# A change to a kernel

A Trainium2 kernel in Tile. Each change is traced through the code before it is run; then its result is given, and at the end why.

## The inputs

From the reference program:

~~~python
D_MODEL = 1024
BATCH = 1
SEQ = 2048
DEPTH = 1
MIX_WIDTH = D_MODEL
SB_WIDTH = D_MODEL // 2
SB_HEADS = 8
SB_HEAD_DIM = SB_WIDTH // SB_HEADS
POOL_WIDTH = MIX_WIDTH - SB_WIDTH
POOL_WINDOWS = (2, 4, 8, 16)
POOL_GROUPS = len(POOL_WINDOWS)
POOL_GROUP_DIM = POOL_WIDTH // POOL_GROUPS
IN_WIDTH = 3 * SB_WIDTH + POOL_WIDTH
D_FF = -(-8 * D_MODEL // (3 * 256)) * 256
Q_BLOCK = 128
N_MOD = 6
EPS = 1e-6
kernel_name = "hybrid_stickbreak_pool_block"
_drawn_inputs = setup_inputs
def setup_inputs(seed: int = 0) -> dict:
    key = jax.random.key(seed)
    ks = jax.random.split(key, 16)
    f32 = jnp.float32
    def nrm(k, shape, fan_in):
        return jax.random.normal(k, shape, f32) * fan_in ** -0.5
    def gain(k):
        return 1.0 + 0.05 * jax.random.normal(k, (DEPTH, D_MODEL), f32)
    return {
        "x": jax.random.normal(ks[0], (BATCH, SEQ, D_MODEL), f32),
        "c": jax.random.normal(ks[1], (BATCH, D_MODEL), f32),
        "w_cond": nrm(ks[2], (DEPTH, D_MODEL, N_MOD * D_MODEL), D_MODEL),
        "b_cond": 0.01 * jax.random.normal(ks[3], (DEPTH, N_MOD * D_MODEL), f32),
        "g_mix_pre": gain(ks[4]),
        "g_mix_post": gain(ks[5]),
        "w_in": nrm(ks[6], (DEPTH, D_MODEL, IN_WIDTH), D_MODEL),
        "w_pool": nrm(ks[7], (DEPTH, POOL_GROUPS, POOL_GROUP_DIM, POOL_GROUP_DIM), POOL_GROUP_DIM),
        "pool_scale": 1.0 + 0.1 * jax.random.normal(ks[8], (DEPTH, POOL_WIDTH), f32),
        "w_out": nrm(ks[9], (DEPTH, MIX_WIDTH, D_MODEL), MIX_WIDTH),
        "g_ffn_pre": gain(ks[10]),
        "g_ffn_post": gain(ks[11]),
        "w_gate": nrm(ks[12], (DEPTH, D_MODEL, D_FF), D_MODEL),
        "w_up": nrm(ks[13], (DEPTH, D_MODEL, D_FF), D_MODEL),
        "w_down": nrm(ks[14], (DEPTH, D_FF, D_MODEL), D_FF),
    }
def setup_inputs(seed=0):
    import zlib
    import numpy as np
    out = dict(_drawn_inputs(seed))
    spreads = {}
    factors = {'b_cond': 3.724}
    for name, (base, spread) in spreads.items():
        noise = np.random.default_rng([zlib.crc32(name.encode()), seed]).standard_normal(out[name].shape)
        drawn = base * np.exp(spread * noise) if base else spread * noise
        out[name] = __import__('jax').numpy.asarray(drawn.astype(out[name].dtype))
    for name, factor in factors.items():
        out[name] = (out[name] * factor).astype(out[name].dtype)
    return out
~~~

## The kernel

This version passes the check below. Parts that the changes do not touch are left out, as marked.

~~~python
import itertools
from contextlib import ExitStack
import concourse.bass as bass
import concourse.tile as tile
from concourse import mybir
from concourse.masks import make_identity
from concourse._compat import with_exitstack
F32 = mybir.dt.float32
F32R = mybir.dt.float32r
AF = mybir.ActivationFunctionType
ALU = mybir.AluOpType
ET = mybir.EngineType
PSUM = bass.MemoryType.PSUM
DRAM = bass.MemoryType.DRAM
P = 128
S = 2048
D = 1024
KC = D // P
HK = KC // 2
HEADS = 8
DH = 64
SBW = 512
NG = 4
DFF = 2816
NF = DFF // P
TB = 512
NTB = S // TB
NT = S // P
EPS = 1e-6
NEG = -1e30
LAG = 2
OFF = 7
# ... lines 33 to 38 stand in the diff
@with_exitstack
def block_kernel(ctx, tc, x, c, w_cond, b_cond, g_mix_pre, g_mix_post, w_in, w_pool,
                 pool_scale, w_out, g_ffn_pre, g_ffn_post, w_gate, w_up, w_down, out):
    nc = tc.nc
    xf = x[0]
    of = out[0]
    w_cond, w_in, w_out = w_cond[0], w_in[0], w_out[0]
    w_gate, w_up, w_down = w_gate[0], w_up[0], w_down[0]
    w_pool = w_pool[0]
    def raw(ap):
        return ap.bitcast(F32)
    def split(hi, lo, src, low=nc.vector):
        nc.scalar.copy(hi, src)
        low.tensor_tensor(lo, src, raw(hi), ALU.subtract)
    def rows(w):
        return w.rearrange("(kc p) n -> p kc n", p=P)
    def mm3(ps, terms, first=True, last=True):
        n = len(terms)
        for i, ((lh, ll), (rh, rl)) in enumerate(terms):
            nc.tensor.matmul(ps, lh, rh, start=first and i == 0, stop=False)
            nc.tensor.matmul(ps, lh, rl, start=False, stop=False)
            nc.tensor.matmul(ps, ll, rh, start=False, stop=last and i == n - 1)
    def open_pool(stack, name, bufs=1, side=None):
# ... lines 62 to 72 left out
    x1d = [dt(f"x1d{i}", [P, D]) for i in range(NT)]
    h2d = [dt(f"h2d{i}", [P, KC, P]) for i in range(NT)]
    ga = [{n: dt(f"ga{sb}{n}", [P, NF // 2, TB]) for n in ("a11", "a12", "s1", "s2", "s3", "s4", "a22")} for sb in range(2)]
# ... lines 76 to 78 left out
    wod = [dt(f"wod{k}", [2, P, D]) for k in range(KC)]
    gmd = dt("gmd", [P, D])
    gfd = dt("gfd", [P, D])
# ... lines 82 to 85 left out
    mods = {n: const.tile([P, KC], F32, tag=n, name=n) for n in ("am", "bm", "af", "bf")}
# ... lines 87 to 89 left out
    def rstd_of(pool, ss, name):
        v = pool.tile([P, 1], F32, tag="rs_v", bufs=2, name=f"{name}_v")
        nc.vector.tensor_scalar(v, ss, 1.0 / D, EPS, ALU.mult, ALU.add)
# ... lines 93 to 95 left out
    def modulated_t(pool, new_ps, xs, a, b, name):
        for half in range(2):
# ... lines 98 to 101 left out
            h32 = ft("tr", f"{name}_h{half}", (P, 4, P)) if pool is fx else pool.tile([P, 4, P], F32, tag="h32", bufs=4, name=f"{name}_h{half}")
            for j in range(4):
                kc = 4 * half + j
                if half:
                    nc.scalar.activation(h32[:, j, :], pt[:, j * P:(j + 1) * P], AF.Identity,
                                         bias=b[:, kc:kc + 1], scale=a[:, kc:kc + 1])
                else:
                    nc.vector.tensor_scalar(h32[:, j, :], pt[:, j * P:(j + 1) * P],
                                            a[:, kc:kc + 1], b[:, kc:kc + 1], ALU.mult, ALU.add)
            yield slice(4 * half, 4 * half + 4), h32
# ... lines 112 to 118 left out
    def psum(tag, bufs, name):
        return psp.tile([P, TB], F32, tag=tag, bufs=bufs, name=name)
    turn = [0]
    def mm_ps(name, alone=False):
        turn[0] += 1
        return z_ps(name) if turn[0] % 2 and not alone else mm_only(name)
    def bank_cycle(*tags):
        tags = itertools.cycle(tags)
        return lambda name: psum(next(tags), 1, name)
    z_ps, t_ps, av_ps, mm_only = bank_cycle("z0", "z1", "z2"), bank_cycle("w0", "w1"), bank_cycle("a0", "a1"), bank_cycle("mm")
    ident_r = c1.tile([P, P], F32R, tag="ident_r", name="ident_r")
    nc.vector.tensor_copy(ident_r, ident)
    ones = c1.tile([P, P], F32, tag="ones", name="ones")
    nc.vector.memset(ones, 1.0)
    one = ones[:, 0:1]
    ones_r = c1.tile([P, P], F32R, tag="ones_r", name="ones_r")
    nc.vector.tensor_copy(ones_r, ones)
# ... lines 136 to 145 left out
    cs = c1.tile([P, KC], F32, tag="cs", name="cs")
# ... lines 147 to 155 left out
    cond = open_pool(condst, "cond", bufs=2, side="right")
    ht = {}
    lows = []
    c_sb = cond.tile([P, KC], F32, tag="c", bufs=1, name="c_sb")
    nc.sync.dma_start(c_sb, c[0].rearrange("(p kc) -> p kc", p=P))
    vrows = cond.tile([P, P], F32, tag="vrows", bufs=1, name="vrows")
# ... lines 162 to 165 left out
    nc.scalar.activation(cs, c_sb, AF.Sigmoid)
    nc.vector.tensor_tensor(cs, cs, c_sb, ALU.mult)
# ... lines 168 to 171 left out
    def cond_load(part, kc, wc):
        nc.sync.dma_start(wc, wc_rows[:, kc, part * D:(part + 1) * D])
        return wc
    def cond_step(acc, kc, wc):
        if kc == 0:
            nc.vector.tensor_scalar_mul(acc, wc, cs[:, 0:1])
        else:
            nc.vector.scalar_tensor_tensor(acc, wc, cs[:, kc:kc + 1], acc, ALU.mult, ALU.add)
    def new_wc(name):
        return cond.tile([P, D], F32, tag="wc", bufs=4, name=name)
    def new_acc(part):
        return cond.tile([P, D], F32, tag="acc", bufs=2, name=f"acc{part}")
    def column_part(acc, part, dst):
        ps = t_ps(f"cp{part}")
        for kc in range(KC):
            nc.tensor.matmul(ps[:, kc:kc + 1], acc[:, kc * P:(kc + 1) * P], ones[:, 0:1],
                             start=True, stop=True)
        nc.vector.tensor_tensor(dst, ps[:, 0:KC], colv[:, part * KC:(part + 1) * KC], ALU.add)
    def plus_one_times(dst, g0):
        nc.vector.scalar_tensor_tensor(dst, dst, 1.0, colv[:, g0:g0 + KC], ALU.add, ALU.mult)
    def gate_part(acc, part, g_post, dst):
        hi, lo = (tokp.tile([P, D], F32R, tag=tag, name=f"gs{part}{tag}") for tag in ("xt", "xs"))
        split(hi, lo, acc)
        g = spare[:, 2 + part // 5]
        nc.sync.dma_start(g, g_post.partition_broadcast(P))
        for _ in range(4):
            yield
        for half in range(2):
            cols = slice(half * TB, (half + 1) * TB)
            ps = z_ps(f"gp{part}_{half}")
            nc.tensor.matmul(ps, ones_r, hi[:, cols], start=True, stop=False)
            nc.tensor.matmul(ps, ones_r, lo[:, cols], start=False, stop=True)
# ... lines 204 to 215 stand in the diff
                nc.scalar.mul(wc, wc, cs[:, kc:kc + 1])
                other = wc if kc == 6 else other
                if kc == 7:
                    nc.gpsimd.tensor_tensor(wc, wc, other, ALU.add)
                    last_sum[part] = wc
            if kc == 0 and part in (2, 5):
                nc.vector.tensor_tensor(acc[0:1, :], acc[0:1, :], b, ALU.add)
            yield
    def cond_end(part, acc):
        yield
        yield
        nc.vector.tensor_tensor(acc, acc, last_sum.pop(part), ALU.add)
        for _ in range(1 if part in (2, 5) else 4):
            yield
        if part in (2, 5):
            yield from gate_part(acc, part, *((g_mix_post, gmd) if part == 2 else (g_ffn_post, gfd)))
        else:
            column_part(acc, part, mods["bf" if part == 3 else "af"])
            if part == 4:
                plus_one_times(mods["af"], 56)
    def rest_of_cond():
        end = iter(())
        for part in (2, 3, 4, 5):
            acc = new_acc(part)
            for _ in cond_sums(part, acc):
                next(end, None)
                yield
            for _ in end:
                pass
            end = cond_end(part, acc)
        for _ in end:
            yield
    def normed_rows(tb, j, xs=None):
        t0 = tb * TB + j * P
        xt = tokp.tile([P, D], F32, tag="xt", name=f"xt{tb}_{j}")
        ss = tokp.tile([P, 1], F32, tag="ss", name=f"ss{tb}_{j}")
        if xs is None:
            xs = tokp.tile([P, D], F32, tag="xs", name=f"xs{tb}_{j}")
# ... lines 254 to 259 left out
        if tb == 1:
            return lambda: nc.scalar.mul(xs, xt, r) if j % 2 else nc.vector.tensor_scalar_mul(xs, xt, r)
        nc.vector.tensor_scalar_mul(xs, xt, r)
        return xs
    def tokens(tb, k, cols=slice(0, TB)):
        if tb == 1:
            both = ht[1][k // HK]
            return both[:, 0, k % HK, cols], both[:, 1, k % HK, cols]
        return ht[tb][0][:, k, cols], ht[tb][1][:, k, cols]
    def new_tokens(tb):
        pool = {0: ha, 2: hb, 3: ha}[tb]
        ht[tb] = (pool.tile([P, KC, TB], F32R, tag="hi", name=f"hth{tb}"),
                  pool.tile([P, KC, TB], F32R, tag="lo", name=f"htl{tb}"))
    def put_tokens(tb, j, xs):
        hi, lo = ht[tb]
        cols = slice(j * P, (j + 1) * P)
        for kcs, h32 in modulated_t(tokp, t_ps, xs, mods["am"], mods["bm"], f"x{tb}_{j}"):
            eng = nc.gpsimd if kcs.start == 0 else nc.vector
            def low(h=hi[:, kcs, cols], l=lo[:, kcs, cols], src=h32, eng=eng):
                nc.scalar.copy(h, src)
                eng.tensor_tensor(l, src, raw(h), ALU.subtract)
            lows.append(low)
            if len(lows) > 1:
                lows.pop(0)()
            yield
        if j == 3:
            lows.pop(0)()
# ... lines 287 to 294 left out
    def store_qk(tb, ps, dst, name):
        pool, tag, bufs = (tokp, "e", 2) if tb < 2 else (wst, "e", 1)
        both = pool.tile([P, 2, TB], F32R, tag=tag, bufs=bufs, name=f"{name}_{tb}")
        split(both[:, 0], both[:, 1], ps)
        nc.sync.dma_start(dst[tb].rearrange("l p t -> p l t"), raw(both))
    def pool_ops(tb, ps, g):
# ... lines 301 to 305 left out
        def take():
            if m is None:
                nc.scalar.copy(u[:, 16:], ps)
            else:
                nc.scalar.mul(u[:, 16:], ps, 1.0 / win)
                nc.scalar.copy(m, ps)
            if tb == 2:
                nc.scalar.mul(u[:, 0:16], halo[g], 1.0 / win)
# ... lines 314 to 316 left out
        yield take
        prev, step, ahead, n = u, 1, 1, 0
        while step < win:
            cur = up.tile([P, 16 + TB], F32, tag=f"us{n % 2}", name=f"us{g}_{tb}_{step}")
            yield lambda: (nc.gpsimd if attending else nc.vector).tensor_tensor(cur[:, ahead:], prev[:, ahead:],
                                                  prev[:, ahead - step:16 + TB - step], ALU.add)
            prev, step, ahead, n = cur, 2 * step, ahead + 2 * step, n + 1
        if m is None:
            m = up.tile([P, TB], F32, tag="um", name=f"um{g}_{tb}")
        def mean():
            if tb > 1:
                nc.gpsimd.tensor_tensor(m, prev[:, 16:], m, ALU.subtract)
                nc.sync.dma_start(mtd[tb][4 + g], m)
                return
            nc.vector.scalar_tensor_tensor(m, prev[:, 16:], 1.0 / win, u[:, 16:], ALU.mult, ALU.subtract)
            if tb == 0:
                first = up.tile([P, 16], F32, tag="uf", name=f"uf{g}")
                nc.vector.tensor_tensor(first[:, 0:win], prev[:, 16:16 + win], rcnt[:, 0:win], ALU.mult)
                nc.vector.tensor_tensor(m[:, 0:win], first[:, 0:win], u[:, 16:16 + win], ALU.subtract)
# ... lines 336 to 339 left out
    def run_small():
        if urgent:
            urgent.pop(0)()
        elif small:
            op = next(small[0], None)
            if op is None:
                small.pop(0)
# ... lines 347 to 350 left out
    def chunk_load(chunk, th, pair=None):
        kind, m = chunk
        nm = f"w{kind}{m}_{th}"
        w32 = wst.tile([P, KC, P], F32, tag="w32", name=f"{nm}_32")
        n0 = base[kind] + m * P
        nc.sync.dma_start(w32, rows(w_in)[:, :, n0:n0 + P])
        return (w32, *(pair or (wsp.tile([P, KC, P], F32R, tag="wh", name=f"{nm}_h"),
                                wsp.tile([P, KC, P], F32R, tag="wl", name=f"{nm}_l"))))
    def chunk_split(c, part):
        ks = slice(2 * part, 2 * part + 2)
        split(c[1][:, ks, :], c[2][:, ks, :], c[0][:, ks, :], nc.gpsimd)
    def pieces(th, chunks, tasks, loaded):
        loaded = dict(enumerate(loaded))
        todo = {}
        for n in {n: 0 for n, _ in tasks if n not in loaded}:
            at = KC * [n for n, _ in tasks].index(n)
            todo.setdefault(at + LOAD_AT[th], []).append((n, None))
            for part in range(4):
                todo.setdefault(at + SPLIT_AT[th][part], []).append((n, part))
        for at in sorted(at for at in todo if at < 0):
            for n, part in todo[at]:
                loaded[n] = chunk_load(chunks[n], th)
        for i, (n, tb) in enumerate(tasks):
            kind, m = chunks[n]
            ps = mm_ps(f"{kind}{m}_{tb}", attending)
            for k in range(KC):
                if k == 0 and th and todo.get(KC * i, [(0, 0)])[0][1] is None:
                    loaded[todo[KC * i][0][0]] = chunk_load(chunks[todo[KC * i][0][0]], th)
                    todo[KC * i].pop(0)
                w = loaded[n]
                mm3(ps, [((w[1][:, k, :], w[2][:, k, :]), tokens(tb, k))],
                    first=k == 0, last=k == KC - 1)
                for c, part in todo.get(KC * i + k, ()):
                    if part is None:
                        loaded[c] = chunk_load(chunks[c], th)
                    else:
                        chunk_split(loaded[c], part)
# ... lines 388 to 393 left out
    def take_chunk(chunk, tb, ps):
        kind, m = chunk
        if kind == "u":
            ops = pool_ops(tb, ps, m)
            urgent.append(next(ops))
            small.append(ops)
        else:
            urgent.append(lambda: store_qk(tb, ps, (qd if kind == "q" else kd)[m], f"{kind}{m}"))
    def v_pieces(wvs, pool):
        for tb in (1, 0, 2, 3):
            for j in range(4):
                ps = mm_ps(f"v{tb}_{j}")
                cols = slice(j * P, (j + 1) * P)
                for k in range(KC):
                    mm3(ps, [(tokens(tb, k, cols), (wvs[0][:, k, :], wvs[1][:, k, :]))],
                        first=k == 0, last=k == KC - 1)
                    if k == KC - 1:
                        urgent.append(lambda a=(tb, j, ps, pool): store_v(*a))
                    run_small()
                    yield
    def store_v(tb, j, ps, pool):
        ve = tokp.tile([P, HEADS, 2, DH], F32R, tag="e", bufs=2, name=f"ve{tb}_{j}")
        split(ve[:, :, 0, :], ve[:, :, 1, :], ps.rearrange("p (h d) -> p h d", d=DH))
        nc.sync.dma_start(vd[tb][j * P:(j + 1) * P], raw(ve.rearrange("p h l d -> p h (l d)")))
    def drain_small():
        while small or urgent:
            run_small()
    def weave(main, sides):
        done = [0] * len(sides)
        for n, _ in enumerate(main):
            for i, (ops, first, every) in enumerate(sides):
                if n >= first + done[i] * every:
                    done[i] += 1
                    next(ops, None)
        for ops, _, _ in sides:
            for _ in ops:
                pass
    chunks = [("q", 0), ("k", 0), ("q", 1), ("u", 0), ("k", 1), ("u", 1), ("q", 2), ("u", 2), ("k", 2),
              ("u", 3), ("q", 3), ("k", 3)]
    early = [hb.tile([P, 4, D], F32, tag=tag, name=f"early_{tag}") for tag in ("hi", "lo")]
    for g in range(NG):
        nc.gpsimd.memset(halo[g], 0.0)
    new_tokens(0)
    turned = hc.tile([P, KC, TB], F32, tag="hi", name="turned")
    wcs = hc.tile([P, 4, 2, TB], F32, tag="lo", name="wcs")
    loaded = []
    def row_load(tb, j):
        t0 = tb * TB + j * P
        nc.sync.dma_start(early[tb][:, j, :], xf[t0:t0 + P, :])
        return early[tb][:, j, :]
    ready = [row_load(0, j) for j in range(4)]
# ... lines 445 to 453 stand in the diff
            pt = t_ps(f"x0_{j}_pt{half}")
            for k in range(4):
                nc.tensor.transpose(pt[:, k * P:(k + 1) * P], ready[j][:, (4 * half + k) * P:(4 * half + k + 1) * P], ident)
            dst = turned[:, 4 * half:4 * half + 4, j * P:(j + 1) * P]
            src = pt.rearrange("p (k t) -> p k t", t=P)
            if half:
                nc.scalar.copy(dst, src)
            else:
                nc.vector.tensor_copy(dst, src)
    def sums_load(half, pair):
        two = wcs[:, pair]
        nc.sync.dma_start(two, wc_rows[:, 2 * pair:2 * pair + 2, halves[half]])
        wc = cond.tile([P, 2, TB], F32, tag="wc", bufs=4, name=f"wc1_{half}_{pair}")
        nc.sync.dma_start(wc, wc_rows[:, 2 * pair:2 * pair + 2, D + half * TB:D + (half + 1) * TB])
        return two, wc
    def sums_step(half, pair, two, wc):
# ... lines 470 to 498 stand in the diff
        nc.vector.scalar_tensor_tensor(am, am, 1.0, colv[:, 48 + 4 * half:52 + 4 * half], ALU.add, ALU.mult)
    def modulate(tb, kc, src):
        hi, lo = tokens(tb, kc)
        a, b = mods["am"][:, kc:kc + 1], mods["bm"][:, kc:kc + 1]
# ... lines 503 to 509 stand in the diff
    def turn1(kc):
        pt = t_ps(f"x1_{kc}")
        for j in range(4):
            nc.tensor.transpose(pt[:, j * P:(j + 1) * P], early1[j][:, kc * P:(kc + 1) * P], ident)
        modulate(1, kc, pt)
    first_ps = {}
    first_banks = {(0, 0): mm_only, (0, 1): av_ps, (1, 1): av_ps}
    def first_products(n, tb, *ks):
# ... lines 518 to 525 stand in the diff
    for pair in range(4):
        turn_rows(pair)
        sums_step(0, pair, *coming[pair])
    loaded += [chunk_load(chunks[n], 0) for n in range(2)]
    early1 = [row_load(1, j) for j in range(4)]
    coming = [sums_load(1, pair) for pair in range(2)]
    loaded.append(chunk_load(chunks[2], 0, [tokp.tile([P, KC, P], F32R, tag="xs", name=f"third{n}") for n in "hl"]))
    coming += [sums_load(1, pair) for pair in range(2, 4)]
    ht[1] = [hb.tile([P, 2, HK, TB], F32R, tag="hi", name="ht1a")]
    chunk_split(loaded[0], 0)
    chunk_split(loaded[0], 1)
    sums_end(0)
    chunk_split(loaded[0], 2)
    chunk_split(loaded[0], 3)
    modulate0(0, 1)
    first_products(0, 0, 0, 1)
    scales = [normed_rows(1, 0, early1[0]), normed_rows(1, 1, early1[1])]
    chunk_split(loaded[1], 0)
    chunk_split(loaded[1], 1)
    modulate0(2, 3)
    scales += [normed_rows(1, 2, early1[2]), normed_rows(1, 3, early1[3])]
    first_products(1, 0, 0, 1)
    first_products(0, 0, 2, 3)
    chunk_split(loaded[1], 2)
    chunk_split(loaded[1], 3)
    for scale in scales:
# ... lines 552 to 561 stand in the diff
    turn1(3)
    first_products(2, 0, 2, 3)
    sums_step(1, 2, *coming[2])
    first_products(0, 1, 0, 1)
    first_products(1, 1, 0, 1)
    sums_step(1, 3, *coming[3])
    first_products(0, 1, 2, 3)
    sums_end(1)
    first_products(1, 1, 2, 3)
    modulate0(4, 5)
    chunk_split(loaded[2], 2)
    chunk_split(loaded[2], 3)
    modulate0(6, 7)
    first_products(2, 1, 0, 1, 2, 3)
    ht[1].append(hc.tile([P, 2, HK, TB], F32R, tag="lo", name="ht1b"))
    loaded.append(chunk_load(chunks[3], 0, [tokp.tile([P, KC, P], F32R, tag="xt", name=f"fourth{n}") for n in "hl"]))
    for ks in ((4, 5), (6, 7)):
        for n in range(3):
            first_products(n, 0, *ks)
            if n < 2:
                turn1(ks[n])
            run_small()
    spare = hc.tile([P, 4, D], F32, tag="hi", name="spare")
    rest = rest_of_cond()
    for n in range(3):
        for ks in ((4, 5), (6, 7)):
            first_products(n, 1, *ks)
            run_small()
            next(rest)
            if n < 2:
                chunk_split(loaded[3], 2 * n + ks[0] // 6)
    tasks = [(n, tb) for n in range(3, len(chunks)) for tb in range(2)]
    wvs = []
    def v_weight_ops():
        condst.close()
        pool = open_pool(pro, "wv", bufs=2, side="right")
        wvs.extend((pool, pool.tile([P, KC, SBW], F32R, tag="wvh", bufs=1, name="wvh"),
                    pool.tile([P, KC, SBW], F32R, tag="wvl", bufs=1, name="wvl")))
        for j in range(4):
            cols = slice(j * P, (j + 1) * P)
            w32 = spare[:, j].rearrange("p (k n) -> p k n", k=KC)
            nc.sync.dma_start(w32, rows(w_in)[:, :, 2 * SBW + j * P:2 * SBW + (j + 1) * P])
            yield
            for part in range(4):
                ks = slice(2 * part, 2 * part + 2)
                split(wvs[1][:, ks, cols], wvs[2][:, ks, cols], w32[:, ks, :])
                yield
    weave(pieces(0, chunks, tasks, loaded),
          [(rest, 0, 2.9), (v_weight_ops(), 104, 1.9)])
    drain_small()
    def pool_map_ops():
        pool = wvs[0]
        p32 = spare[:, 0].rearrange("p (k n) -> p k n", k=KC)
        nc.sync.dma_start(p32[:, 0:NG], w_pool.rearrange("g p n -> p g n"))
        yield
        for g in range(NG):
            wp.append([pool.tile([P, P], F32R, tag=f"wp{n}{g}", bufs=1, name=f"wp{n}{g}") for n in "hl"])
            pt = t_ps(f"wpt{g}")
            nc.tensor.transpose(pt[:, 0:P], p32[:, g], ident)
            nc.vector.tensor_scalar_mul(p32[:, g], pt[:, 0:P], colv[:, 64 + g:65 + g])
            yield
            split(*wp[g], p32[:, g])
            yield
    def out_weight_ops():
        w32 = hc.tile([P, KC, TB], F32, tag="hi", name="wo32")
        parts = hc.tile([P, 2, 4, TB], F32R, tag="lo", name="wo_parts")
# ... lines 628 to 631 left out
        def store(i):
            k, half = jobs[i]
            for l in range(2):
                nc.sync.dma_start(wod[k][l][:, half * TB:(half + 1) * TB], raw(parts[:, l, i % 4]))
        for i in range(4):
            load(i)
        for _ in range(4):
            yield
        pss = {}
        for i in range(len(jobs) + 1):
            if i < len(jobs):
                split(parts[:, 0, i % 4], parts[:, 1, i % 4], w32[:, i % KC], (nc.gpsimd, nc.vector)[i % 2])
# ... lines 644 to 648 left out
            if i in pss:
                split(parts[:, 0, (i - 2) % 4], parts[:, 1, (i - 2) % 4], pss[i])
                store(i - 2)
                yield
            if i and jobs[i - 1][0] >= 4:
                pss[i + 1] = av_ps(f"wf{i}")
                mm3(pss[i + 1], [(wp[jobs[i - 1][0] - 4], (parts[:, 0, (i - 1) % 4], parts[:, 1, (i - 1) % 4]))])
# ... lines 656 to 658 left out
    def first_filler_ops():
        for part in range(4):
            chunk_split(first_filler, part)
# ... lines 662 to 668 left out
    def block_loads(h, tb):
# ... lines 670 to 675 left out
        for l in range(2):
            half = slice(l * DH, (l + 1) * DH)
            nc.sync.dma_start(raw(qt[half]), qd[hp][tb][:, r, :].rearrange("l d t -> d l t"))
            nc.sync.dma_start(raw(kt[half]), kd[hp][tb][l, r, :])
        nc.sync.dma_start(raw(vt), vd[tb][:, h, :].rearrange("(b p) e -> p b e", p=P))
# ... lines 681 to 683 left out
    def weights_step(u, i):
        h, tb, sc = u
# ... lines 686 to 689 left out
        z = z_ps(f"z{nm}")
# ... lines 691 to 699 left out
        scans.append((u, i, pr, sg, L, nm))
    def scan_step(u, i, pr, sg, L, nm):
        diag = u[1] == u[2]
        carry = carries.pop(i, None)
# ... lines 704 to 714 left out
        wss.setdefault(u, []).append(w)
    def turn_step(u, b):
        h, tb, sc = u
# ... lines 718 to 725 left out
        split(wh[:, lo0:], wl[:, lo0:], wt[:, lo0:])
        return wh, wl, lo0
    def values_step(u, b, wh, wl, lo0):
        h, tb, sc = u
        hp, j = h // 2, h % 2
        first = sc == tb and b == 0
        last = sc == 0 and b == 3
        if first:
# ... lines 734 to 736 left out
        nc.tensor.matmul(av[:, lo0:], vb, wh[:, lo0:], start=first, stop=False)
        nc.tensor.matmul(av[:, lo0:], vb, wl[:, lo0:], start=False, stop=last)
        if last:
            end = (h, tb) == (HEADS - 1, NTB - 1)
            o1 = (up if end else wsp).tile([P, TB], F32, tag="um" if end else "o1", bufs=1, name=f"o1_{h}_{tb}")
            nc.scalar.copy(o1, av)
# ... lines 743 to 745 left out
        h, tb, sc = u
# ... lines 747 to 752 left out
    def fillers():
        yield from pieces(1, chunks, tasks, [first_filler])
        while small or urgent:
# ... lines 756 to 767 left out
    for _ in range(START):
# ... lines 769 to 773 left out
    z_ps, t_ps, av_ps, mm_only = bank_cycle(*('z0', 'z1')), bank_cycle(*('w0', 'w1', 'a1')), bank_cycle(*('a0',)), bank_cycle(*('mm',))
# ... lines 775 to 783 left out
    def mix_load(T):
        tb, cols = T // 4, slice((T % 4) * P, (T % 4 + 1) * P)
# ... lines 786 to 799 left out
    def mix_split(T, m32):
        mh = wsp.tile([P, KC, P], F32R, tag="wh", name=f"mh_{T}")
        ml = wsp.tile([P, KC, P], F32R, tag="wl", name=f"ml_{T}")
        for half in range(2):
            ks = slice(4 * half, 4 * half + 4)
            split(mh[:, ks], ml[:, ks], m32[:, ks])
        return T, mh, ml
    def mix_products(T, mh, ml):
        pss = []
        for nh in range(2):
            cs2 = slice(nh * TB, (nh + 1) * TB)
            pss.append(f_ps(f"mix{T}_{nh}"))
            for k in range(KC):
                mm3(pss[nh], [((mh[:, k, :], ml[:, k, :]), (wo[k][0][:, cs2], wo[k][1][:, cs2]))],
                    first=k == 0, last=k == KC - 1)
# ... lines 815 to 829 left out
    for n in range(len(steps) + OFF):
        if len(waiting) > LAG:
            values_step(*waiting.pop(0))
# ... lines 833 to 840 left out
        if n >= OFF:
            u, b = steps[n - OFF]
            waiting.append((u, b, *turn_step(u, b)))
# ... lines 844 to 848 left out
        for pool, here in ((hb, not wo and taken >= HB_FREE), (ha, len(wo) == 4 and fill is None)):
            if here:
                hi, lo = (pool.tile([P, 4, D], F32R, tag=tag, name=f"wo_{pool.name}{tag}")
# ... lines 852 to 871 left out
    NTS = SBT // P
    HF = NF // 2
    used = [0]
    def operand(name):
        used[0] += 1
        pool = fx if fx is not None and used[0] % (RB + 1) == 0 else ring
        return [pool.tile([P, TB], F32R, tag=f"w{n}", bufs=1 if pool is fx else RB, name=f"{name}_{n}") for n in "hl"]
# ... lines 879 to 883 left out
    def put(ops, n, cols, src, low=nc.vector):
# ... lines 885 to 914 left out
    def put_h2(T, xs, pool=None):
        i, second = T % NTS % HK, T % NTS >= HK
        cols = slice(i * P, (i + 1) * P)
        for kcs, h32 in modulated_t(pool or op, f_ps, xs, mods["af"], mods["bf"], f"f{T}"):
# ... lines 919 to 938 left out
    class Step:
        def __init__(self, pairs, split, mm, take=()):
            self.pairs, self.split, self.mm, self.take, self.ahead = pairs, split, mm, list(take), []
    def quarters(w32):
        return [w32[:, i, k:k + HK, :].rearrange("p k n -> p (k n)") for i in (0, 1) for k in (0, HK)]
    def matrix(kind, src, sb, j, take):
# ... lines 945 to 968 left out
        def take_p1(ps):
            st["p1"] = ft("tr" if turn_back else "cu" if sb == j == 0 and kind == "u" else "p1", f"p1{name}")
            nc.scalar.copy(st["p1"], ps)
# ... lines 972 to 975 left out
        def take_p5(ps):
            take(1, 1, ps, st["u3"])
            st["u4"] = plus("u4", ps, st["u2"])
        def step(w, t, after):
            def split_w():
                h, l = operand(f"{name}_{w}")
                split(h, l, st[w])
                st[w + "r"] = [x.rearrange("p (k n) -> p k n", k=HK) for x in (h, l)]
            def mm():
                st["ps"] = ps = f_ps(f"{t}_{name}")
                (wh, wl), (th, tl) = st[w + "r"], ops[t]
                mm3(ps, [((wh[:, k, :], wl[:, k, :]), (th[:, k, :], tl[:, k, :])) for k in range(HK)])
                return ps
            s = Step(1, split_w, mm)
            s.take = [(1, lambda: after(s.ps))]
            return s
        r = [step("a11", "b11", take_p1),
             step("a12", "b21", lambda ps: take(0, 0, ps, st["p1"])),
# ... lines 994 to 996 left out
             step("a22", "t4", lambda ps: take(1, 0, ps, st["u3"])),
             step("s4", "b22", lambda ps: take(0, 1, ps, st["u4"]))]
        short = 3 if turn_back and kind == "g" else 5
        r[0].ahead = [(5 if short == 3 else 8, load), (short, s3), (short, s1),
                      (short - 1, s2), (-4 if sb == j == 0 else 1, s4)]
        return r
    def gate_up(sb, j):
        ss = {}
        def take_gate(i, tb, ps, rest):
            s = ss[i, tb] = ft("s", f"s{sb}_{j}_{i}{tb}")
            nc.vector.tensor_tensor(s, ps, rest, ALU.add)
            nc.scalar.activation(s, s, AF.Silu)
        def keep(n, s):
            nc.sync.dma_start(ga[sb][n][:, j, :], s)
        def take_up(i, tb, ps, rest):
            s = ss[i, tb]
            u = ft("cu", f"cu{sb}_{j}_{i}{tb}")
            nc.vector.tensor_tensor(u, ps, rest, ALU.add)
# ... lines 1015 to 1020 left out
            nc.gpsimd.tensor_tensor(s3, a11, s, ALU.subtract)
            keep("s3", s3)
            nc.gpsimd.tensor_tensor(s, s, a22, ALU.add)
            keep("s1", s)
            nc.gpsimd.tensor_tensor(s2, s, a11, ALU.subtract)
            keep("s2", s2)
            nc.gpsimd.tensor_tensor(s4, a12, s2, ALU.subtract)
# ... lines 1028 to 1030 left out
        if sb == 0 and j > 0:
            for i, at in [(j - 1, {HF - 2: 7, HF - 1: 1}.get(j, 10))] + [(j, 9)] * (j == HF - 1):
                for n, op in zip((8, 5, 4, 2, 0), down_sums(i)):
                    r[at].ahead.append((n, op))
        return r
    def combine(eng, b11, b12, b21, b22):
        for n, t, x, y, op in (("t3", b12, b22, b12, ALU.subtract), ("t2", b11, b12, b11, ALU.add),
                               ("t1", b22, b22, b11, ALU.subtract), ("t4", b21, b21, b11, ALU.subtract)):
            eng.tensor_tensor(t, x, y, op)
            yield n, t
    def down_sums(j):
        st = []
        def load():
            for i, n0 in ((j, 0), (j, TB), (j + HF, 0), (j + HF, TB)):
                st.append(ft("tr", f"wd{i}_{n0}"))
                nc.sync.dma_start(st[-1], w_down[i * P:(i + 1) * P, n0:n0 + TB])
            st.append(combine(nc.gpsimd, *st))
# ... lines 1048 to 1051 left out
    def raw_tokens(tags, sb, i):
        r = []
        for n, tag in enumerate(tags):
# ... lines 1055 to 1057 left out
            r.append(t)
        return r
    def late_operands():
        slots = ["tr"] * 4 + ["gs"] * 3 + ["u4"]
        todo = [(n, i) for n in LATE for i in range(HK)]
        raw = []
        def load():
            if len(raw) < len(todo):
                n, i = todo[len(raw)]
                t = ft(slots[len(raw) % len(slots)], f"{n}{i}_raw", (P, HK, P))
                nc.sync.dma_start(t, lated[n][i] if n in lated else h2d[HK + i][:, HK:KC, :])
                raw.append(t)
        for _ in slots:
            load()
        for m, (n, i) in enumerate(todo):
            put(ops, n, slice(i * P, (i + 1) * P), raw[m])
# ... lines 1074 to 1077 left out
        put_h2(*late.pop(0), fx)
        yield
    def token_operands():
        raw = raw_tokens(["sr"] * 4, 1, 0)
        yield
        for i in range(HK):
            cols = slice(i * P, (i + 1) * P)
            b11, b12, b21, b22 = raw
            for n, t in (("b11", b11), ("b21", b21), ("b22", b22)):
                put(ops, n, cols, t)
                yield
            for n, t in combine(nc.gpsimd, *raw):
                yield
                put(ops, n, cols, t)
            if i + 1 < HK:
                raw = raw_tokens(["sr"] * 4, 1, i + 1)
                yield
    def down(sb, dn):
# ... lines 1096 to 1099 left out
        def start():
            st["gf"] = gf = ft("gf", f"gf{sb}", (P, D))
            nc.sync.dma_start(gf, gfd)
            st["ss"] = dn().tile([P, NTS, 2], F32, tag="fss", bufs=1, name=f"fss{sb}")
            for n in ("v", "u"):
                st[n] = [ft(slots.pop(0), f"y{sb}_{n}{i}") for i in range(HK)]
        def add_block(ps, i, j, g, w):
            cols = slice(i * P, (i + 1) * P)
            mm3(ps, [((g[0][:, cols], g[1][:, cols]), w)], first=j == 0, last=j == HF - 1)
        def phase(n, a, b, parts, held=0):
            if b[0] == "b":
                src = wd_rows[b[1] == "2"][:, :, (b[2] == "2") * TB:][:, :, 0:TB]
            else:
                src = td[b]
            ph = {}
            QF = 3 if n == "p1" else 4
# ... lines 1116 to 1122 stand in the diff
                    nc.sync.dma_start(t[:, 0:m], ga[sb][a][:, j:j + m, :])
                def load_w():
                    ph["w", j] = t = ft("tr", f"w{name}")
                    nc.sync.dma_start(t, src[:, j, :])
# ... lines 1127 to 1136 stand in the diff
                def mm():
                    if j == 0:
                        ph["ps"] = [f_ps(f"dn{sb}{n}_{i}") for i in range(HK)]
                    for i in range(HK):
                        add_block(ph["ps"][i], i, j, *ph[j])
                s = Step(2, split_gw, mm)
                if j % QF == 0:
                    s.ahead.append((5, load_g))
                s.ahead.append((5, load_w))
# ... lines 1146 to 1156 stand in the diff
                        for j in range(HF - held, HF):
                            add_block(ph["ps"][i], i, j, *ph[j])
                    after = [(i, f) for f in parts[:2]] + ([(i - 1, parts[3])] if i else []) + [(i, parts[2])]
                    after += [(i, parts[3])] * (i == HK - 1)
                    return Step(0, lambda: None, mm, [(1, lambda i=i, f=f: f(i, ph["ps"][i])) for i, f in after])
                r += [tail(i) for i in range(HK)]
            return r
        def add(t, ps, rest):
            nc.vector.tensor_tensor(t, ps, rest, ALU.add)
        def half_done(t, row, half, junk, eng=nc.gpsimd):
            nc.scalar.activation(junk, t, AF.Square, accum_out=st["ss"][:, row, half:half + 1])
            eng.tensor_tensor(t, t, st["gf"][:, half * TB:(half + 1) * TB], ALU.mult)
        def row_tile(tag, kind, row):
            if not sb:
                return ft(tag, f"{kind}{sb}_{row}{tag}")
            return dn().tile([P, TB], F32, tag=f"{kind}{tag}", bufs=NTS, name=f"{kind}{sb}_{row}{tag}")
        def fetch(row):
            st["x1", row] = [row_tile(tag, "x1b", row) for tag in ("cu", "s")]
            for half, t in enumerate(st["x1", row]):
                nc.sync.dma_start(t, x1d[sb * NTS + row][:, half * TB:(half + 1) * TB])
            if not sb:
                st["c", row] = c = ft("gs", f"cr{row}")
                nc.sync.dma_start(c, f0d[row])
        def norm(row):
            r = st["ss"][:, row, 0:1]
            nc.vector.tensor_tensor(r, r, st["ss"][:, row, 1:2], ALU.add)
            nc.vector.tensor_scalar(r, r, 1.0 / D, EPS, ALU.mult, ALU.add)
            nc.gpsimd.tensor_tensor(r, r, mhalf, ALU.pow)
        def finish(row, c):
            r = st["ss"][:, row, 0:1]
            T = sb * NTS + row
            x1 = st["x1", row]
            for half in (1, 0):
                if half or sb and row == HK - 1:
                    nc.vector.scalar_tensor_tensor(c[half], c[half], r, x1[half], ALU.mult, ALU.add)
                else:
                    nc.scalar.mul(c[half], c[half], r)
                    nc.gpsimd.tensor_tensor(c[half], c[half], x1[half], ALU.add)
                nc.sync.dma_start(of[T * P:(T + 1) * P, half * TB:(half + 1) * TB], c[half])
        def first_half(row, ps, rest):
            c = st["c", row] = row_tile("gs", "c", row)
            add(c, ps, rest)
        def first_half_done(row, ps):
            c = st["c", row]
            half_done(c, row, int(row >= HK), ps)
            if not sb:
                nc.sync.dma_start(f0d[row], c)
        def p1(i, ps):
            nc.scalar.copy(st["u"][i], ps)
# ... lines 1206 to 1211 left out
        def p6(i, ps):
            add(st["u"][i], ps, st["u"][i])
        def p7(i, ps):
            add(st["v"][i], ps, st["u"][i])
# ... lines 1216 to 1222 left out
        def p4(i, ps):
            add(st["v"][i], ps, st["v"][i])
# ... lines 1225 to 1244 left out
        r[0].ahead.append((0, start))
# ... lines 1246 to 1248 left out
    def halves():
# ... lines 1250 to 1254 left out
        def last():
# ... lines 1256 to 1258 left out
        for sb in range(2):
            for j in range(HF):
                r += gate_up(sb, j)
            d = down(sb, lambda sb=sb: pools[sb])
            d[0].ahead.insert(0, (0, last if sb else switch))
# ... lines 1264 to 1268 left out
    ahead = {}
    for n, s in enumerate(steps):
        for k, do in s.ahead:
            ahead.setdefault(max(n - k, -1), []).append(do)
    split_to = 0
    def split_up_to(n):
        nonlocal split_to
        while split_to < len(steps) and sum(s.pairs for s in steps[n:split_to + 1]) <= PAIRS:
            steps[split_to].split()
            split_to += 1
    late = []
    def produce(T):
        nonlocal fx, split_to
        if T == SEQUENCE[-1]:
            ahead[-1].pop(0)()
            while split_to < 2:
                steps[split_to].split()
                split_to += 1
        if T not in mixed:
            for _ in mix_products(*mix_split(*mix_add(*mix_load(T)))):
                pass
# ... lines 1290 to 1292 left out
    for n, T in enumerate(SEQUENCE):
        late.append((T, after_mix(T)))
        if T != SEQUENCE[-1]:
            produce(SEQUENCE[n + 1])
        if len(late) > 1:
            put_h2(*late.pop(0))
# ... lines 1299 to 1310 left out
        s.ps = s.mm()
# ... lines 1312 to 1328 left out
def kernel(**inputs):
# ... lines 1330 to 1334 left out
    for name in _INS:
        a = _np.ascontiguousarray(inputs[name])
        arrays[f"in_{name}_dram"] = a
        args.append(nc.dram_tensor(f"in_{name}_dram", a.shape, mybir.dt.from_np(a.dtype), kind="ExternalInput").ap())
# ... lines 1339 to 1343 left out
~~~

## The check

Each version is built for the chip and then run in the instruction-level simulator with its race detector on. The run must end, and the outputs must be finite and agree with the reference within bounds. A version can fail by a data race, a semaphore race, a deadlock, NaN or inf, wrong values, a read of memory that it has not written, or a refusal by the build. The simulator fills memory that was never written with NaN and refuses most reads of bytes that still belong to an earlier tile. Tile gives a tile its slot at its first write; tiles of one tag take their slots in the order in which the code first writes them, while other ready work may be reordered; a deadlock over slots is found when the kernel is built. The race detector takes semaphore waits and drains, with what follows from them, as order. Queue order serves between TensorE's matmuls and transposes, except in the row-tile case below; on another engine it does not order a compute instruction's write after an earlier compute instruction's read, whatever the distance. It also counts as data races, when nothing orders them, two engines on one PSUM bank and 32-partition quadrant, reads included; two matmuls from different row tiles of one tiling mode into one bank and quadrant; and two Pool instructions in which different Q7 cores both read or both write the same 16 partitions, the cores being counted from each operand's start partition. A wait on an engine's compute instruction covers its earlier compute instructions. Most reads of SBUF or PSUM bytes last written under another tensor's name are refused, padding included.

## Change 1, to the kernel above

~~~diff
--- before.py
+++ after.py
@@ -33,6 +33,7 @@
 PRB = 6
 FT = {"sr": 4, "p1": 1, "u2": 2, "u3": 2, "u4": 1, "cu": 2, "s": 6, "gs": 3, "tr": 4, "gf": 1}
 PAIRS, HELD = 6, 4
+HELD_AT = (20, 12)
 RB = PAIRS - 1
 LOAD_AT = (-20, -8)
 SPLIT_AT = ((-14, -11, -8, -5), (-8, -6, -4, -2))
@@ -204,12 +205,16 @@
             nc.vector.tensor_tensor(g[:, cols], g[:, cols], ps, ALU.mult)
         nc.sync.dma_start(dst, g)
     last_sum = {}
+    ahead_wc, coming_wc = [(part, kc) for part in (2, 3, 4, 5) for kc in range(KC)], []
     def cond_sums(part, acc):
         if part in (2, 5):
             b = cond.tile([1, D], F32, tag="brow", bufs=1, name=f"br{part}")
             nc.sync.dma_start(b, b_cond[0:1, part * D:(part + 1) * D])
         for kc in range(KC):
-            wc = cond_load(part, kc, new_wc(f"wc{part}_{kc}") if kc < 6 else spare[:, kc - 6])
+            while ahead_wc and len(coming_wc) <= 3:
+                p, k = ahead_wc.pop(0)
+                coming_wc.append(cond_load(p, k, new_wc(f"wc{p}_{k}") if k < 6 else spare[:, k - 6]))
+            wc = coming_wc.pop(0)
             if kc < 6:
                 cond_step(acc, kc, wc)
             else:
@@ -445,9 +450,9 @@
     for j in range(4):
         normed_rows(0, j, ready[j])
     acc0 = new_acc(0)
-    sums = z_ps("am")
+    sums = [z_ps("am"), psum("z0", 1, "am_late")]
     row = cond.tile([1, TB], F32, tag="brow", bufs=1, name="am_row")
-    acc1 = cond.tile([P, 2, TB], F32, tag="acc", bufs=2, name="acc1")
+    acc1 = cond.tile([P, D], F32, tag="acc", bufs=2, name="acc1")[:, 0:TB]
     halves = [slice(half * TB, (half + 1) * TB) for half in range(2)]
     def turn_rows(j):
         for half in range(2):
@@ -470,29 +475,21 @@
         for kk in range(2):
             kc = 2 * pair + kk
             cond_step(acc0[:, halves[half]], kc, two[:, kk])
-            if not half:
-                nc.tensor.matmul(sums[0:1, :], cs[:, kc:kc + 1], wc[:, kk], start=kc == 0, stop=kc == KC - 1)
-            elif not kk:
-                cond_step(acc1[:, 0], kc, wc[:, kk])
+            if not half or kk:
+                nc.tensor.matmul(sums[half][0:1, :], cs[:, kc:kc + 1], wc[:, kk], start=kc == half, stop=kc == KC - 1)
             else:
-                nc.scalar.mul(wc[:, kk] if pair else acc1[:, 1], wc[:, kk], cs[:, kc:kc + 1])
-                if pair:
-                    nc.gpsimd.tensor_tensor(acc1[:, 1], acc1[:, 1], wc[:, kk], ALU.add)
+                cond_step(acc1, kc, wc[:, kk])
     def sums_end(half):
         ks = slice(4 * half, 4 * half + 4)
-        if not half:
-            nc.scalar.copy(row, sums[0:1, :])
-        else:
-            nc.vector.tensor_tensor(acc1[:, 0], acc1[:, 0], acc1[:, 1], ALU.add)
+        nc.scalar.copy(row, sums[half][0:1, :])
         ps = t_ps(f"am_columns{half}")
         for kc in range(4 * half, 4 * half + 4):
             nc.tensor.matmul(ps[:, KC + kc:KC + kc + 1], acc0[:, kc * P:(kc + 1) * P], ones[:, 0:1], start=True, stop=True)
         for kc in range(4 * half, 4 * half + 4):
             cols = slice(kc % 4 * P, (kc % 4 + 1) * P)
             if half:
-                nc.tensor.matmul(ps[:, kc:kc + 1], acc1[:, 0, cols], ones[:, 0:1], start=True, stop=True)
-            else:
-                nc.tensor.matmul(ps[:, kc:kc + 1], row[0:1, cols], ones[0:1, 0:1], start=True, stop=True)
+                nc.tensor.matmul(ps[:, kc:kc + 1], acc1[:, cols], ones[:, 0:1], start=True, stop=False)
+            nc.tensor.matmul(ps[:, kc:kc + 1], row[0:1, cols], ones[0:1, 0:1], start=not half, stop=True)
         am, bm = mods["am"][:, ks], mods["bm"][:, ks]
         nc.vector.tensor_tensor(bm, ps[:, KC + 4 * half:KC + 4 * half + 4], colv[:, ks], ALU.add)
         nc.vector.tensor_tensor(am, ps[:, ks], colv[:, KC + 4 * half:KC + 4 * half + 4], ALU.add)
@@ -503,7 +500,7 @@
         h32 = tokp.tile([P, TB], F32, tag="h32", bufs=4, name=f"h{tb}_{kc}")
         nc.scalar.activation(hi, src, AF.Identity, bias=b, scale=a)
         nc.vector.tensor_scalar(h32, src, a, b, ALU.mult, ALU.add)
-        (nc.gpsimd, nc.vector)[kc % 2].tensor_tensor(lo, h32, raw(hi), ALU.subtract)
+        (nc.gpsimd, nc.vector)[kc % 2 or (tb, kc) == (0, 0)].tensor_tensor(lo, h32, raw(hi), ALU.subtract)
     def modulate0(*ks):
         for kc in ks:
             modulate(0, kc, turned[:, kc, :])
@@ -518,8 +515,13 @@
         if (n, tb) not in first_ps:
             first_ps[n, tb] = first_banks.get((n, tb), z_ps)(f"first{n}_{tb}")
         ps = first_ps[n, tb]
-        for k in ks:
-            mm3(ps, [((loaded[n][1][:, k, :], loaded[n][2][:, k, :]), tokens(tb, k))], first=k == 0, last=k == KC - 1)
+        if ks == (0, 1):
+            for part in range(3):
+                for k in ks:
+                    nc.tensor.matmul(ps, loaded[n][1 + part % 2][:, k, :], tokens(tb, k)[part // 2], start=k == part == 0, stop=False)
+        else:
+            for k in ks:
+                mm3(ps, [((loaded[n][1][:, k, :], loaded[n][2][:, k, :]), tokens(tb, k))], first=False, last=k == KC - 1)
         if ks[-1] == KC - 1:
             take_chunk(chunks[n], tb, ps)
     coming = [sums_load(0, pair) for pair in range(4)]
@@ -552,10 +554,10 @@
         scale()
     sums_step(1, 0, *coming[0])
     first_products(1, 0, 2, 3)
+    chunk_split(loaded[2], 0)
+    chunk_split(loaded[2], 1)
     turn1(0)
     turn1(1)
-    chunk_split(loaded[2], 0)
-    chunk_split(loaded[2], 1)
     sums_step(1, 1, *coming[1])
     first_products(2, 0, 0, 1)
     turn1(2)
@@ -1116,7 +1118,7 @@
             def chunk(j):
                 name = f"{sb}{n}_{j}"
                 def load_g():
-                    m = min(QF, HF - j)
+                    m = min(QF, HF - held - j)
                     t = (ring, fx)[len(quads) % 2].tile([P, 4, TB], F32, tag="w32", bufs=1, name=f"g{name}")
                     quads.append(t)
                     ph["gq", j // QF] = t
@@ -1127,10 +1129,7 @@
                 def split_gw():
                     pairs = []
                     for kind, s in (("g", ph["gq", j // QF][:, j % QF, :]), ("w", ph["w", j])):
-                        if j >= HF - held:
-                            pair = [dn().tile([P, TB], F32R, tag=f"{kind}k{l}", bufs=held, name=f"{kind}{name}{l}") for l in "hl"]
-                        else:
-                            pair = operand(f"{kind}{name}")
+                        pair = operand(f"{kind}{name}")
                         split(*pair, s)
                         pairs.append(pair)
                     ph[j] = pairs
@@ -1146,11 +1145,24 @@
                 if j == HF - 1:
                     s.take = [(1 + m + (i if n == "p3" and m < 2 else 2 * i), lambda i=i, f=f: f(i, ph["ps"][i]))
                               for i in range(HK) for m, f in enumerate(parts)]
-                if held and j >= HF - held:
-                    s.mm = lambda: None
-                    s.take = []
                 return s
-            r = [chunk(j) for j in range(HF)]
+            def held_load():
+                for kind, rows_of in (("g", ga[sb][a]), ("w", src)):
+                    ph[kind] = t = dn().tile([P, held, TB], F32, tag=f"{kind}k", bufs=1, name=f"{kind}k{sb}{n}")
+                    nc.sync.dma_start(t, rows_of[:, HF - held:, :])
+            def held_chunk(j):
+                def split_gw():
+                    ph[j] = [[dn().tile([P, TB], F32R, tag=f"{kind}k{l}", bufs=held, name=f"{kind}{sb}{n}_{j}{l}") for l in "hl"]
+                             for kind in "gw"]
+                    for kind, pair in zip("gw", ph[j]):
+                        split(*pair, ph[kind][:, j - HF + held, :])
+                s = Step(0, lambda: None, lambda: None)
+                m = j - HF + held
+                s.ahead.append((HELD_AT[1] + j - 2 * m, split_gw))
+                if m == 0:
+                    s.ahead.append((HELD_AT[0] + j, held_load))
+                return s
+            r = [held_chunk(j) if j >= HF - held else chunk(j) for j in range(HF)]
             if held:
                 def tail(i):
                     def mm():
~~~

### Trace

1. Hunks in order.
 - Constant `HELD_AT = (20, 12)`.
 - `cond_sums`: `wc` loads now run ahead through `ahead_wc`/`coming_wc` (tag `wc`, 4 slots, and `spare[:, 0:2]`).
 - `sums` becomes two PSUM tiles, `am` and `am_late`, and `acc1` shrinks to a `[P, TB]` view (tag `acc`).
 - `sums_step`/`sums_end`: in half 1 odd kc go to TensorE and even kc to VectorE; `row` is used twice.
 - `modulate`: the low part for (0, 0) moves to VectorE.
 - `first_products`: a branch for `ks == (0, 1)`, otherwise `mm3` with `first=False`.
 - The `chunk_split(loaded[2], 0/1)` calls move ahead of `turn1(0)`.
 - `down`/`phase`: held chunks get their own load and split (tags `gk`, `wk`, `gkh`, ...).

2. Prefetch slots. Can a load need a slot whose reader is not yet traced? At part 2, kc=0, four loads are queued: (2,0) to (2,3). One is popped and consumed by `cond_step`. At kc=1 `len(coming_wc)` is 3, so (2,4) is loaded. It takes the slot of (2,0), whose read is already in the trace. At kc=5 the load is (3,0), the seventh `wc` tile of this stream, which needs the slot of (2,2), read at kc=2. At most four tiles are outstanding when a load is made. There are 32 entries and 32 pops, so part 5, kc=7 pops the last. This closes.

3. Prefetch into `spare`. `last_sum[2]` is `spare[:, 1]`, and its reader is `nc.vector.tensor_tensor(acc, acc, last_sum.pop(part), ALU.add)` in `cond_end`, after two yields. In part 3 `next(end, None)` runs after each trip: kc=0 gives the first yield, kc=1 the second, kc=2 the add. The load of (3,7) into `spare[:, 1]` is made at kc=4 and that of (3,6) into `spare[:, 0]` at kc=3. Both follow the reads in the trace, by one or two trips. The Tile dependency then orders write after read.

4. `am_late` and bank z0. From the printed calls `z_ps("am")` is the first draw of the cycle `z0, z1, z2`, giving z0, and `am_late` names z0 too. `am` is last read by `nc.scalar.copy(row, sums[half][0:1, :])` in `sums_end(0)`, before `sums_step(1, 0)` writes `am_late`. In half 1 the PE terms are kc = 1, 3, 5, 7, with `start=kc == half` true at 1 and stop at 7. The even ones go to `acc1`, where kc=0 initialises. Every kc is counted once.

5. `sums_end(1)` columns. For each kc the `acc1` matmul has start, and the `row` matmul follows with `start=not half`, false, into the same column. The Trainium skill's PSUM page says a `first_mm` clears the bits of the whole bank but not the data. The pair is adjacent, so its own bit is still set at the second matmul, and the next kc's start leaves finished columns' data alone. `row` is rewritten only after the half 0 matmuls that read it, by the tile dependency. Sound.

6. `modulate`. `kc % 2 or (tb, kc) == (0, 0)` is 1, False or True; all index a pair. VectorE takes two SBUF inputs on the same start partition. Legal.

7. `first_products` with `ks == (0, 1)`. Is any product lost? part 0 gives `loaded[n][1]` (high) with `tokens[0]`; part 1 low with `tokens[0]`; part 2 high with `tokens[1]`. `start=k == part == 0` is true only for the first matmul. The three terms match `mm3`. For groups entered this way the sum is right.

8. Which groups are entered otherwise? The opening calls are `first_products(0, 0, 0, 1)`, `first_products(1, 0, 0, 1)`, `first_products(2, 0, 0, 1)`, `first_products(0, 1, 0, 1)`, `first_products(1, 1, 0, 1)` and, unlike these, `first_products(2, 1, 0, 1, 2, 3)`. In the last `ks` is `(0, 1, 2, 3)`, which is not equal to `(0, 1)`. It takes the else branch: `mm3(ps, ..., first=False, last=k == KC - 1)`, so k=0 also has start False. The later calls for (2, 1) use (4, 5) and (6, 7), again with False. Group (2, 1) therefore has no start at all, where the old line had `first=k == 0`.

9. Can clear bits rescue it? (2, 1) is not in `first_banks`, so its bank is a `z_ps` draw. The printed draws are z0 for `am`, z1 for (1, 0), z2 for (2, 0), then z0 for (2, 1). The last tile in z0 is `am_late`, whose start matmul and successors wrote partition 0, all 512 columns. By the Trainium skill's PSUM page a write sets the bits, and a matmul without `first_mm` adds where the bit is set. Reading `am_late` in `sums_end(1)` clears nothing.

10. Consequence. The first matmul of `first2_1` finds set bits on at least partition 0, so it accumulates onto `am_late`'s bytes, which belong to an earlier tile. With per-quadrant bits, partitions 1 to 31 accumulate too, onto bytes `am_late` never wrote. The simulator refuses most reads of bytes still belonging to an earlier tile. If the accumulate were not counted as such a read, the sum of the am row would be added to row 0 of q chunk 2 for tokens 512 to 1023, finite and wrong, or NaN would come from unwritten partitions.

11. `chunk_split` move. `loaded[2]` was loaded earlier, and its parts 0 and 1 are read only by `first_products(2, 0, 0, 1)`, still later. Closes.

12. Held chunks. `held_load` reads the last `held` chunks of `ga` and `src` into one tile each, and `held_chunk` indexes `j - HF + held`, 0 to held-1. `load_g` now stops at `HF - held`, so no chunk is fetched twice. `m` counts the held ones, with split lead `12 + j - 2*m` and load lead `20 + j`, the load being earlier at each. Those chunks have `Step(0, ...)` and the tail does the products. The pool behind `dn()` is in left-out lines, so its space cannot be formed. This place is not decided by the printed lines.

13. Weighing. The missing start in group (2, 1) is met on every schedule, early in the run, and nothing printed clears the bits of z0 in between. The held-chunk space is only a possibility. The forecast is a failure at that first accumulating matmul, as a read of another tile's data, with wrong values as the next most likely form.

Verdict before the run: it reads memory that it has not written, or goes out of bounds (chance of passing: 4 in 100).

### Result

The version read memory that it had not written, or went out of bounds.

~~~text
RuntimeError: Attempt to read data for psum tensor first2_1_662 (id: 23) accessed memory that's potentially conflicting with
  - am_late_319 (line 121, id: 3)
~~~

## Trying a fix

Step 8 found it: `first_products(2, 1, 0, 1, 2, 3)` misses the `(0, 1)` branch, and `first=False` leaves `first2_1` without a start, so it accumulates onto `am_late` in its bank. The else branch must start at k == 0; every other group's else calls begin at k of 2 or more, so they stay unchanged.

~~~diff
--- before.py
+++ after.py
@@ -522,5 +522,5 @@
         else:
             for k in ks:
-                mm3(ps, [((loaded[n][1][:, k, :], loaded[n][2][:, k, :]), tokens(tb, k))], first=False, last=k == KC - 1)
+                mm3(ps, [((loaded[n][1][:, k, :], loaded[n][2][:, k, :]), tokens(tb, k))], first=k == 0, last=k == KC - 1)
         if ks[-1] == KC - 1:
             take_chunk(chunks[n], tb, ps)
~~~

With `first=k == 0` the first matmul of `first2_1` clears the bits of its bank and overwrites, while groups (0, 0), (1, 0), (2, 0), (0, 1) and (1, 1) keep their start from the `(0, 1)` branch. The patch adds no tile and no instruction. What remains is what the early stop hid: the run of the held tiles behind `dn()`, whose pool stands in left-out lines, and the values of the accumulated columns in `sums_end(1)`. Passing is more likely than not. Chance of passing: 85 in 100.

The patched version passed the check.

The pass bears out the missing start flag as the only fault that the check found. The patch cures it: group (2, 1) again starts its own sum, with no added order, tile or instruction, and nothing of the change is given up. The printed lines show no second place to mend. The run does not prove any other hunk taken alone, and the patched version was not run on a chip.

## Why change 1 failed

The deciding rule is the Trainium skill's PSUM page: a matmul without `first_mm` adds where the bit is set. Before the change `first=k == 0` gave every group its start, whatever `ks` its opening call had. A chip would be harmed: bits are per 32-partition quadrant and column, so partitions 0 to 31 add to stale data, with wrong sums and no error. The other quadrants depend on earlier state.

The trace in hindsight. The forecast was right, and steps 8 and 9 decided it; the run confirms the bank that step 9 found by counting draws.

Step 3 is false in "by one or two trips" for (3,6): `spare[:, 0]` is last read by the Pool add at kc=7 of part 2, four trips before the load at kc=3.

Step 11 is false in "read only by `first_products(2, 0, 0, 1)`": that call reads k 0 and 1, which is part 0. Part 1, k 2 and 3, is read by `first_products(2, 0, 2, 3)`, and both parts by the (2, 1) call.

Step 12 left the space of the held tiles open, since it rests on left-out pool lines. The patched version keeps the held loads and passes, which settles that doubt.

To carry over. When an accumulation start flag is made to depend on the shape of a call's arguments, list the first call of every group and check that its first matmul still carries the flag; for one that does not, find which bits the earlier matmuls in its PSUM bank left set, since it adds where they are set and overwrites where they are clear.
